# Conditioned transformer stack: attention, feed-forward, gMLP and latent attention

A Trainium2 kernel in Tile, and a series of changes to it. Each change is traced through the code, then its result is given.

The kernel carries 256 tokens of 2048 features, held transposed in `X`, through attention, feed-forward, gMLP and latent-attention stages whose gains and shifts come from conditioning vectors. Weights arrive by DMA in "raw" tiles; ScalarE and VectorE split them into a high and a low part, and TensorE sums three products per block in one PSUM bank. Activations live as split tiles or pairs in 36 slots of the tag "ab", with small temporaries under "t" and "pT". Past `sc1` and `sh1`, the conditioning columns are computed by a generator that `step` and `need` resume between the main products. Semaphores are generated from the recorded reads and writes of each tile, and a tile that finds no free slot waits until an earlier tile of its tag is released.

## The inputs

The reference program's inputs, by name, type and shape:

~~~text
x: float32 [1, 256, 2048]
c: float32 [1, 2048]
w_mod: float32 [1, 2048, 12288]
b_mod: float32 [1, 12288]
norm_attn: float32 [1, 2048]
w_in: float32 [1, 2048, 3664]
attn_sinks: float32 [1, 16]
kv_norm: float32 [1, 256]
w_uk: float32 [1, 16, 256, 64]
w_uv: float32 [1, 16, 256, 64]
rel_bias: float32 [32, 32]
w_out: float32 [1, 2048, 2048]
norm_ffn: float32 [1, 2048]
w_up: float32 [1, 2048, 11264]
conv_w: float32 [1, 3, 5632]
conv_b: float32 [1, 5632]
w_down: float32 [1, 5632, 2048]
norm_final: float32 [2048]
c_2: float32 [1, 2048]
ada_w_2: float32 [2, 2048, 6144]
ada_b_2: float32 [2, 6144]
norm_g_2: float32 [2, 2048]
a_w_in_2: float32 [1, 2048, 12288]
a_ln_g_2: float32 [1, 4096]
a_ln_b_2: float32 [1, 4096]
a_w_s_2: float32 [1, 16, 128, 128]
a_b_s_2: float32 [1, 16, 128]
a_w_out_2: float32 [1, 4096, 2048]
kv_ada_w_2: float32 [2048, 4096]
kv_ada_b_2: float32 [4096]
kv_norm_g_2: float32 [2048]
kv_w_dkv_2: float32 [2048, 576]
kv_g_kva_2: float32 [512]
kv_w_ukv_2: float32 [512, 4096]
kv_g_kn_2: float32 [128]
kv_g_kr_2: float32 [64]
b_w_in_2: float32 [1, 2048, 2560]
b_g_qa_2: float32 [1, 512]
b_w_uq_2: float32 [1, 512, 3072]
b_g_qn_2: float32 [1, 128]
b_g_qr_2: float32 [1, 64]
b_w_out_2: float32 [1, 2048, 2048]
~~~

## The kernel

This version passes the check below. Parts that the changes do not touch are left out, as marked.

~~~python
import math
from contextlib import ExitStack
import numpy as np
import concourse.bacc as bacc
import concourse.bass as bass
import concourse.tile as tile
from concourse import mybir
from concourse.bass_utils import run_bass_kernel_spmd
F32 = mybir.dt.float32
F32R = mybir.dt.float32r
BF16 = mybir.dt.bfloat16
I32 = mybir.dt.int32
AF = mybir.ActivationFunctionType
OP = mybir.AluOpType
AX = mybir.AxisListType
PSUM = bass.MemoryType.PSUM
DRAM = bass.MemoryType.DRAM
P = 128
T = 256
D = 2048
DB = D // P
FF = 5632
GW = 4096
EPS = 1e-6
NEG = -1e30
LOW = -3e38
QF = 11
QG = 8
SLOT = 520
LO = SLOT - T
SLOTS = 36
BUFS = {"t": 9, "pT": 5, "s": 3}
NRAW, NW = 5, 5
WOB = (0, 2)
NPRE, NMID, NF, NG = 3, 2, 6, 5
RP, RWA, RWB, RF, RG, RM = 1.0, 2.0, 1.0, 0.82, 0.5, 0.6
WA = 1024 + 256 + 128 + 128 + 80
LATE = (0, 200, 200)
PAIRS = [(j, 8 + j) for j in range(8)]
COLS = ["sc1", "g1"]
MODS = ["sc1", "sh1", "g1", "sc2", "sh2", "g2", "shA", "scA", "gA", "kvsh", "kvsc", "shB", "scB", "gB"]
def _blocks(w):
    k, n = w.shape
    return w.reshape(k // P, P, n // P, P).transpose(2, 1, 0, 3)
def _cols(v):
    return v.reshape(-1, P).T
def _layout(a):
    c = np.ascontiguousarray
    m = {}
    x = a["x"][0]
    m["xT"] = c(x.reshape(T, DB, P).transpose(2, 1, 0))
    wm, wa, wk = a["w_mod"][0], a["ada_w_2"], a["kv_ada_w_2"]
    bm, ba, bk = a["b_mod"][0], a["ada_b_2"], a["kv_ada_b_2"]
    def col(w, j):
        return w[..., j * D:(j + 1) * D]
    def at(m_, a_, k_):
        return {"sh1": col(m_, 0), "sc1": col(m_, 1), "g1": col(m_, 2), "sh2": col(m_, 3),
                "sc2": col(m_, 4), "g2": col(m_, 5), "shA": col(a_[0], 0), "scA": col(a_[0], 1),
                "gA": col(a_[0], 2), "kvsh": col(k_, 0), "kvsc": col(k_, 1), "shB": col(a_[1], 0),
                "scB": col(a_[1], 1), "gB": col(a_[1], 2)}
    ws, bs = at(wm, wa, wk), at(bm, ba, bk)
    m["w_cols"] = c(np.stack([ws[n].reshape(4, 4, P, 4, 512).transpose(3, 0, 2, 1, 4) for n in COLS])
                    ).reshape(len(COLS), 4, 4, P, 2048)
    m["wmods"] = c(np.stack([ws[n].reshape(D, DB, P).transpose(1, 2, 0) for n in MODS]))
    m["c_row"], m["c2_row"] = c(a["c"]), c(a["c_2"])
    parts, off, at_ = [], {}, 0
    def vec(name, v):
        nonlocal at_
        v = _cols(v)
        off[name] = at_
        at_ += v.shape[1]
        parts.append(v)
    vec("c", a["c"][0])
    for n in MODS:
        vec("b_" + n, bs[n])
    vec("norm_attn", a["norm_attn"][0])
    vec("norm_ffn", a["norm_ffn"][0])
# ... lines 78 to 131 left out
def _constants():
# ... lines 133 to 158 left out
    k["cosT"] = np.tile(cos.T, (4, 1))
    k["sinT"] = np.tile(sin.T, (4, 1))
# ... lines 161 to 166 left out
class Build:
    def __init__(self, ctx, nc, tc, ap, off, out):
        self.ctx, self.nc, self.tc, self.ap, self.off, self.out = ctx, nc, tc, ap, off, out
        pool = lambda name, **kw: ctx.enter_context(tc.tile_pool(name=name, **kw))
# ... lines 171 to 180 left out
    def bank(self):
        return self.ps.tile([P, 512], F32, name="bank", tag="bank")
    def tmp(self, tag="t", shape=(P, T), dt=F32, bufs=None):
        return self.tp.tile(list(shape), dt, name=tag, tag=tag, bufs=BUFS.get(tag, bufs))
    def act(self):
        return self.ab.tile([P, SLOT], F32R, name="act", tag="ab")
    def pair(self):
        return self.ab.tile([P, 2, T], F32, name="pair", tag="ab")
    def vec(self, name, j=0, n=1):
        o = self.off[name] + j
        return self.vecs[:, o:o + n]
    def load_const(self, name):
        src = self.ap[name]
        t = self.con.tile(list(src.shape), F32, name="k_" + name)
        self.nc.sync.dma_start(t, src)
        return t
    def evac(self, out, in_, scale=1.0, which=None):
        if which is None:
            self.flip ^= 1
            which = self.flip
        if which:
            self.nc.scalar.activation(out, in_, AF.Copy, scale=scale)
        elif scale == 1.0:
            self.nc.vector.tensor_copy(out, in_)
        else:
            self.nc.vector.tensor_scalar(out, in_, scale, None, op0=OP.mult)
    def split(self, src, turned=False):
        ab = self.act()
        hi, lo = ab[:, :T], ab[:, LO:]
# ... lines 210 to 213 left out
        return ab
    def rsqrt(self, ss, n, scale, more=None):
        nc = self.nc
        x = self.tmp("rs_x", (P, n))
        if more is None:
            nc.vector.tensor_scalar(x, ss, scale, EPS, op0=OP.mult, op1=OP.add)
        else:
            nc.vector.scalar_tensor_tensor(x, ss, scale, more, op0=OP.mult, op1=OP.add)
        h = self.tmp("rs_h", (P, n), I32)
        nc.vector.tensor_scalar(h, x.bitcast(I32), 1, None, op0=OP.arith_shift_right)
        y = self.tmp("rs_i", (P, n), I32)
        nc.vector.tensor_scalar(y, h, -1.0, float(0x5F3759DF), op0=OP.mult, op1=OP.add)
        y = y.bitcast(F32)
        for it in range(3):
            a = self.tmp("rs_a", (P, n))
            nc.vector.scalar_tensor_tensor(a, y, -0.5, x, op0=OP.mult, op1=OP.mult)
            b = self.tmp("rs_b", (P, n))
            nc.vector.tensor_mul(b, a, y)
            z = self.tmp("rs_y", (P, n), bufs=4)
            nc.vector.scalar_tensor_tensor(z, b, 1.5, y, op0=OP.add, op1=OP.mult)
            y = z
        return y
    def diagonal(self, r):
        diag = self.tmp("t", (P, 2, P))
        for tb in range(2):
            self.chain = self.nc.vector.tensor_scalar(diag[:, tb], self.ident, r[:, tb:tb + 1], None, op0=OP.mult).ins
        return diag
    def row(self, diag):
        ps = self.bank()
        self.nc.tensor.matmul(ps[:, :T], self.ones, diag.rearrange("p a b -> p (a b)"), start=True, stop=True)
        out = self.tmp("row", (P, T), bufs=2)
        self.nc.scalar.copy(out, ps[:, :T])
        return out
    def token_sums(self, acc, n=P):
        ps = self.bank()
        for tb in range(2):
            self.nc.tensor.matmul(ps[:, tb:tb + 1], acc[:n, tb * P:(tb + 1) * P], self.ones[:n, :1],
                                  start=True, stop=True)
        return ps[:, :2]
    def add_square(self, acc, src, first, scale=1.0):
        if first:
            self.nc.scalar.activation(acc, src, AF.Square, scale=scale)
# ... lines 256 to 259 left out
    def load(self, src, n=2048):
        raw = self.wp.tile([P, 2048], F32, name="raw", tag="raw", bufs=NRAW)
        self.nc.sync.dma_start(raw[:, :n], src)
        return raw
    def parts(self, raw, lo, hi):
        nc, n = self.nc, hi - lo
        h = self.wp.tile([P, 1024], F32R, name="wh", tag="wh", bufs=NW)
        l = self.wp.tile([P, 1024], F32R, name="wl", tag="wl", bufs=NW)
        nc.scalar.activation(h[:, :n], raw[:, lo:hi], AF.Copy)
        nc.vector.tensor_sub(l[:, :n], raw[:, lo:hi], h[:, :n].bitcast(F32))
        return h, l
    def product(self, ps, hl, xs, first=True, last=True, width=P, ext=0):
        mm = self.nc.tensor.matmul
        h, l = hl
        n = T + ext
        for k, x in enumerate(xs):
            s = slice(k * width, (k + 1) * width)
            mm(ps[:, :n], h[:, s], x[:, :n], start=first and k == 0, stop=False)
            mm(ps[:, :T], h[:, s], x[:, LO:], start=False, stop=False)
            mm(ps[:, :n], l[:, s], x[:, :n], start=False, stop=last and k == len(xs) - 1)
    def weights(self, src, kt, rate):
        raw = self.load(src, kt * P)
        hl = [self.parts(raw, k * P, min(k + 8, kt) * P) for k in range(0, kt, 8)]
        self.step(rate)
        return hl
    def multiplied(self, hl, xs, ext=0):
        ps = self.bank()
        for i, part in enumerate(hl):
            self.product(ps, part, xs[8 * i:8 * i + 8], i == 0, i == len(hl) - 1, ext=ext)
        return ps
    def block(self, src, xs, rate, ext=0):
        return self.multiplied(self.weights(src, len(xs), rate), xs, ext)
    def opening(self, src, n, sums, roots, rest):
        w = [self.weights(src(i), DB, 0) for i in range(NPRE)]
        out = [self.multiplied(w[0], self.xg, 2)]
        diag = self.diagonal(roots(sums()))
        out += [self.multiplied(w[i], self.xg, 2) for i in range(1, NMID)]
        R = self.row(diag)
        out += [self.multiplied(w[i], self.xg, 2) for i in range(NMID, NPRE)]
        with self.tc.issue_after(self.chain):
            rest(0, R)
            for i in range(NPRE, n):
                out.append(self.block(src(i), self.xg, 0, 2))
                rest(i - 2, R)
        return out, R
    def half_blocks(self, src, xs, rate, whole=None, between=None):
        raw = self.load(src)
        out = []
        for e in range(2):
            ps = self.bank()
            if whole is None:
                self.product(ps, self.parts(raw, e * 1024, e * 1024 + 1024), xs)
            else:
                for k, x in enumerate(whole):
                    self.nc.tensor.matmul(ps[:, :T], raw[:, e * 1024 + k * P:e * 1024 + k * P + P], x,
                                          start=k == 0, stop=k == 7)
            out.append(ps[:, :T])
            if e == 0 and between is not None:
                between()
        self.step(rate)
        return out
    def token_product(self, banks, hl, xs, width, k0, kt):
        mm = self.nc.tensor.matmul
        h, l = hl
        for kk, x in enumerate(xs):
            s = slice(kk * width, (kk + 1) * width)
            k = k0 + kk
            for tb in range(2):
                xh, xl = x[:, tb * P:(tb + 1) * P], x[:, LO + tb * P:LO + (tb + 1) * P]
                ps = banks[tb][:, :width]
                mm(ps, xh, h[:, s], start=k == 0, stop=False)
                mm(ps, xh, l[:, s], start=False, stop=False)
                mm(ps, xl, h[:, s], start=False, stop=k == kt - 1)
    def token_block(self, srcs, xs, width, rate):
        banks = [self.bank(), self.bank()]
        k = 0
        for src in srcs:
            raw = self.load(src, 4 * width)
            for j in range(2):
                hl = self.parts(raw, j * 2 * width, (j + 1) * 2 * width)
                self.token_product(banks, hl, xs[k:k + 2], width, k, len(xs))
                k += 2
            self.step(rate)
        return banks
    def mod_tile(self, name):
        if name not in self.mod:
            self.mod[name] = [self.con.tile([P, DB], F32, name="m_" + name), 0]
        return self.mod[name][0]
    def mod_part(self, name, j):
        i = MODS.index(name)
        src = "c_row" if i < 6 else "c2_row"
        if self.c_src != src:
            self.c_src = src
            self.c_all = self.wp.tile([P, D], F32, name="c_all", tag="c_all", bufs=1)
            if i < 6:
                self.nc.sync.dma_start(self.c_all[:1], self.ap[src])
                for q in range(4):
                    s = slice(q * 512, q * 512 + 512)
                    ps = self.bank()
                    self.nc.tensor.matmul(ps, self.ones[:1], self.c_all[:1, s], start=True, stop=True)
                    self.nc.scalar.activation(self.c_all[:, s], ps, AF.Silu)
            else:
                self.nc.sync.dma_start(self.c_all, self.ap[src].to_broadcast((P, D)))
                self.nc.scalar.activation(self.c_all, self.c_all, AF.Silu)
        raw = self.wp.tile([P, D], F32, name="mraw", tag="raw", bufs=NRAW)
        self.nc.sync.dma_start(raw, self.ap["wmods"][i, j])
        out = self.mod_tile(name)
        with self.tc.high_priority(offset=-self.late):
            self.nc.vector.tensor_tensor_reduce(out=raw, in0=raw, in1=self.c_all, scale=1.0,
                                                scalar=self.vec("b_" + name, j), op0=OP.mult, op1=OP.add,
                                                accum_out=out[:, j:j + 1])
        self.mod[name][1] += 1
    def mod_cols(self, name, q):
        nc = self.nc
        bank = self.bank()
        for i in range(4):
            raw = self.load(self.ap["w_cols"][COLS.index(name), q, i])
            for e in range(4):
                nc.tensor.matmul(bank[32 * e:32 * e + 32], self.cact[:, 4 * i + e], raw[:, e * 512:e * 512 + 512],
                                 start=i == 0, stop=i == 3)
            if i < 3:
                yield
        line = self.pair().rearrange("p a b -> p (a b)")
        nc.scalar.copy(line, bank)
        ps = self.bank()
        for b in range(4):
            nc.tensor.matmul(ps[:, b:b + 1], line[:, b * P:(b + 1) * P], self.ones[:, :1], start=True, stop=True)
        s = slice(4 * q, 4 * q + 4)
        nc.vector.tensor_add(self.mod_tile(name)[:, s], ps[:, :4], self.vec("b_" + name, 4 * q, 4))
        self.mod[name][1] += 4
        yield
    def mod_rest(self):
        for name in MODS[2:]:
            if name in COLS:
                for q in range(4):
                    yield from self.mod_cols(name, q)
            else:
                for j in range(DB):
                    self.mod_part(name, j)
                    yield
    def step(self, rate):
        self.credit += rate
        while self.credit >= 1.0:
            self.credit -= 1.0
            next(self.bg, None)
    def need(self, name):
        while name not in self.mod or self.mod[name][1] < DB:
            next(self.bg)
        return self.mod[name][0]
    def gain(self, g, sc, name):
        out = self.con.tile([P, sc.shape[1]], F32, name=name)
        self.nc.vector.scalar_tensor_tensor(out, sc, 1.0, g, op0=OP.add, op1=OP.mult)
        return out
    def modulated(self, R, gain, shift, blocks, whole=None):
        xs = []
        for a in blocks:
            t = self.tmp()
            self.nc.vector.tensor_mul(t, self.X[:, a], R)
            if whole is None:
                f = self.tmp()
            else:
                if a % 2 == 0:
                    two = self.pair()
                f = two[:, a % 2]
                whole.append(f)
            self.nc.scalar.activation(f, t, AF.Identity, bias=shift[:, a:a + 1], scale=gain[:, a:a + 1])
            xs.append(self.split(f))
        return xs
# ... lines 428 to 448 left out
    def norm_root(self, blocks, feats):
        acc = self.tmp("nacc", bufs=1)
        for i, b in enumerate(blocks):
            self.add_square(acc[:b.shape[0]], b, i == 0)
        return self.rsqrt(self.token_sums(acc, blocks[0].shape[0]), 2, 1.0 / feats)
    def normed(self, blocks, root, gain):
        R = self.row(self.diagonal(root))
        xs = []
        for i, b in enumerate(blocks):
            f = self.tmp()
            self.nc.vector.scalar_tensor_tensor(f, b, gain[:, i:i + 1], R, op0=OP.mult, op1=OP.mult)
            xs.append(self.split(f))
        return xs
# ... lines 462 to 478 left out
    def transposed(self, src, which=1):
# ... lines 480 to 484 left out
        return out
    def values(self, ps, pT, v0, v1):
        mm = self.nc.tensor.matmul
        mm(ps[:, :T], v0, pT[:, :T], start=True, stop=False)
        mm(ps[:, P:T], v1, pT[:, T:3 * P], start=False, stop=True)
    def attend(self, heads, q, kk, vv, h0, step, mask, sinks, whole):
# ... lines 491 to 523 left out
        yield
        ps_o = self.bank()
        mm = nc.tensor.matmul
        for r in range(2):
            mm(ps_o[r * 64:r * 64 + 64, :T], vv(r, 0), pTs[r][:, :T], start=True, stop=False)
        for r in range(2):
            mm(ps_o[r * 64:r * 64 + 64, P:T], vv(r, 1), pTs[r][:, T:3 * P], start=False, stop=True)
        if whole is not None:
            self.nc.scalar.copy(_turned(whole), _two(ps_o[:, :T]))
        yield self.split(ps_o[:, :T], turned=True)
    def setup(self):
        nc = self.nc
        self.vecs = self.load_const("vecs")
        self.ones = self.con.tile([P, P], F32, name="ones")
        nc.vector.memset(self.ones, 1.0)
        self.cact = self.con.tile([P, DB, 32], F32, name="cact")
        nc.vector.memset(self.cact, 0.0)
        nc.scalar.activation(self.cact[:, :, 0], self.vec("c", 0, DB), AF.Silu)
        self.c_src = None
        self.X = self.con.tile([P, DB, T], F32, name="X")
        self.acc = self.con.tile([P, T], F32, name="ssacc")
        a = self.mod_cols("sc1", 0)
        for q in range(4):
            next(a)
            self.mod_part("sh1", q)
            if q == 0:
                nc.sync.dma_start(self.X, self.ap["xT"])
                self.ident = self.load_const("ident")
            if q == 1:
                ss = self.bank()
                for k in range(DB):
                    sq = self.tmp()
                    nc.scalar.activation(sq, self.X[:, k], AF.Square)
                    for tb in range(2):
                        nc.tensor.matmul(ss[:, tb:tb + 1], sq[:, tb * P:(tb + 1) * P], self.ones[:, :1],
                                         start=k == 0 and tb == 0, stop=k == DB - 1 and tb == 1)
                self.R = self.row(self.diagonal(self.rsqrt(ss[:, :2], 2, 1.0 / D)))
        self.bg = self.mod_rest()
        self.identb = self.con.tile([P, P], BF16, name="identb")
        nc.vector.tensor_copy(self.identb, self.ident)
    def tables(self, pool):
        nc = self.nc
        self.causal = pool.tile([P, 384], F32, name="causal")
        nc.sync.dma_start(self.causal, self.ap["causal"])
        self.sinks = pool.tile([P, 16], F32, name="sinks")
        nc.sync.dma_start(self.sinks, self.ap["sinks"].to_broadcast((P, 16)))
        onehot, bneg, rel = (self.tmp("pT", (32, n)) for n in (384, 384, 32))
        for t, n in ((onehot, "onehot"), (bneg, "bneg"), (rel, "rel_bias")):
            nc.sync.dma_start(t, self.ap[n])
        ps = self.bank()
        nc.tensor.matmul(ps[:32, :384], rel, onehot, start=True, stop=True)
        bt = self.tmp("pT", (32, 384))
        nc.vector.tensor_add(bt, ps[:32, :384], bneg)
        self.bias = self.dr.tile([32, 384], F32, name="bias")
        nc.sync.dma_start(self.bias, bt)
    def first_attention(self):
        nc, ap = self.nc, self.ap
        with self.tc.tile_pool(name="pa", bufs=1, reuse_waits="tile") as pool:
            isc = 64 ** -0.5 * 16 ** -0.5
            rate = RP
            gain = self.con.tile([P, DB], F32, name="gg1")
            xs = []
            def modulated(blocks):
                s = slice(blocks[0], blocks[-1] + 1)
                nc.vector.scalar_tensor_tensor(gain[:, s], self.mod_tile("sc1")[:, s], 1.0,
                                               self.vec("norm_attn", blocks[0], len(blocks)), op0=OP.add, op1=OP.mult)
                xs.extend(self.modulated(self.R, gain, self.mod_tile("sh1"), blocks))
            sums = [self.bank() for _ in range(7)]
            def tile_of(k):
                raw = self.load(ap["w_a"][k], WA)
                x = xs[k]
                hl = [self.parts(raw, 0, 1024), self.parts(raw, 1024, WA)]
                for i in (12, *range(12)):
                    h, l = hl[i // 8]
                    n = 80 if i == 12 else P
                    s = slice(i % 8 * P, i % 8 * P + n)
                    ps = sums[i // 2][:n, i % 2 * T:i % 2 * T + T]
                    mm = nc.tensor.matmul
                    mm(ps, h[:, s], x[:, :T], start=k == 0 and i % 2 == 0, stop=False)
                    mm(ps, h[:, s], x[:, LO:], start=False, stop=False)
                    mm(ps, l[:, s], x[:, :T], start=False, stop=k == DB - 1 and (i % 2 == 1 or i == 12))
            modulated(range(4))
            a = self.mod_cols("sc1", 1)
            for k in range(4):
                tile_of(k)
                next(a)
                self.mod_part("sh1", 4 + k)
            modulated(range(4, 8))
            self.tables(pool)
            done = 4
            for k in range(8, DB):
                self.mod_part("sc1", k)
                self.mod_part("sh1", k)
                modulated(range(k, k + 1))
                for _ in range(2):
                    if done < k:
                        tile_of(done)
                        done += 1
            tile_of(DB - 1)
            keys = self.pair()
            kiT = keys[:, 0]
            ps = sums[6]
            nc.scalar.copy(kiT[:64], ps[:64, :T])
            nc.scalar.copy(kiT[64:], ps[:64, :T])
            wiT = self.tmp("t", (16, T))
            nc.scalar.activation(_turned(wiT), _two(ps[64:80, :T]), AF.Copy, scale=isc)
            def taken(i, turned):
                out = self.pair()
                o, ps = out.rearrange("p e t -> p (e t)"), sums[i]
                if turned:
                    o, ps = (z.rearrange("p (a b) -> p a b", a=4) for z in (o, ps))
                    o = o[:, :, ::-1]
                nc.scalar.copy(o, ps)
                return out
            qis = [taken(i, True) for i in range(4)]
            kv = taken(5, False)
            ckv = taken(4, False)
            ps = self.bank()
            wi = pool.tile([P, 2, 16], F32, name="wi")
            for tb in range(2):
# ... lines 644 to 656 left out
            idx = pool.tile([P, 384], F32, name="idx")
            def index(i, qi):
                for e in range(2):
                    for r, ps in enumerate(self.scores(qi[:, e], kiT)):
                        d = self.tmp("pT", (P, 384))
                        nc.scalar.activation(d, ps[:, :384], AF.Relu)
                        h = 4 * i + 2 * e + r
                        for b, (o, n) in enumerate(((0, P), (P, T))):
                            src = self.causal if h == 0 else idx
                            nc.vector.scalar_tensor_tensor(idx[:, o:o + n], d[:, o:o + n], wi[:, b, h:h + 1],
                                                           src[:, o:o + n], op0=OP.mult, op1=OP.add)
            va = pool.tile([P, 2, P], F32, name="va")
# ... lines 669 to 672 left out
            work = [idx, pool.tile([P, 384], F32, name="idx2")]
# ... lines 674 to 687 left out
            def first(j):
                g = self.attend(PAIRS[j], q_pairs[j // 2][:, j % 2], kv[:, 0], lambda r, tb: va[:, tb, r * 64:r * 64 + 64],
                                j, 8, None, self.sinks, None)
                next(g)
                return g
            def second(j):
                g = self.attend((2 * j, 2 * j + 1), q_pairs[4 + j // 2][:, j % 2], kh[j // 2][:, j % 2],
                                lambda r, tb: vh[j // 2][:, tb, (j % 2) * P + r * 64:(j % 2) * P + r * 64 + 64],
                                16 + 2 * j, 1, penb, None, whole(j))
                next(g)
                return g
            def values():
                raw = self.load(ap["w_uv"])
                hl = [self.parts(raw, k * 1024, k * 1024 + 1024) for k in range(2)]
                vh.extend(self.pair() for _ in range(4))
                for cb in range(2):
                    s = slice(cb * 512, cb * 512 + 512)
                    banks = [self.bank(), self.bank()]
                    for k in range(2):
                        self.token_product(banks, [x[:, s] for x in hl[k]], cs[k:k + 1], 512, k, 2)
                    for tb in range(2):
                        for e in range(2):
                            self.evac(vh[2 * cb + e][:, tb], banks[tb][:, e * T:e * T + T], which=1)
            def keys_of(half):
                raw = self.load(ap["w_uk"][:, half * 1024:half * 1024 + 1024], 1024)
                hl = self.parts(raw, 0, 1024)
                for i in range(2):
                    kh.append(self.pair())
                    for e in range(2):
                        ps = self.bank()
                        o = (2 * i + e) * T
                        self.product(ps, [x[:, o:o + T] for x in hl], cs)
                        self.evac(kh[-1][:, e], ps[:, :T], which=1)
            gens = []
            for n in range(16):
                p = n - 5
                query(n, (lambda: next(gens[p])) if 0 <= p < 8 else None)
                if 0 <= p < 8:
                    mix.append(next(gens[p]))
                if n < 4:
                    index(n, qis[n])
                elif n < 8:
                    top(2 * n - 8)
                    top(2 * n - 7)
                if n == 4:
                    root = self.norm_root([ckv[:, 0], ckv[:, 1]], 256)
                if n == 13:
                    cs = self.normed([ckv[:, 0], ckv[:, 1]], root, self.vec("kvnorm", 0, 2))
                if n == 8:
                    pen = work[1]
                    nc.vector.tensor_scalar(pen, idx, LOW / 2, NEG, op0=OP.is_gt, op1=OP.mult)
                    penb = pool.tile([P, 384], BF16, name="penb")
                    nc.vector.tensor_add(penb, pen, self.causal)
                if 3 <= n < 11:
                    gens.append(first(n - 3))
            keys_of(0)
            gens.append(second(0))
            values()
            gens.append(second(1))
            keys_of(1)
            g1 = self.need("g1")
            rate = RWA
            for j in range(8):
                turn = lambda: next(gens[8 + j])
                for e, ps in enumerate(self.half_blocks(ap["w_out"][0, j], mix, rate, between=turn)):
                    self.residual(2 * j + e, ps, g1)
                mix_b.append(next(gens[8 + j]))
                if j < 6:
                    gens.append(second(j + 2))
        rate = RWB
        gg = self.gain(self.vec("norm_ffn", 0, DB), self.need("sc2"), "gg2")
        xg = []
        for j in range(8):
            for e, ps in enumerate(self.half_blocks(ap["w_out"][1, j], mix_b, rate, pairs if j in WOB else None)):
                b = 2 * j + e
                self.residual(b, ps, g1)
                xg.append(self.scaled(b, gg))
                self.add_square(self.acc, self.X[:, b], b == 0)
        self.gg, self.xg = gg, xg
    def ffn(self):
        nc, ap = self.nc, self.ap
# ... lines 769 to 800 left out
        for q in range(4):
            g2 = self.need("g2")
            if q == 3:
                gA = self.gain(self.vec("nA", 0, DB), self.need("scA"), "ggA0")
                gg = self.con.tile([P, DB], F32, name="ggA")
# ... lines 806 to 815 left out
    def gmlp(self):
# ... lines 817 to 819 left out
        with self.tc.tile_pool(name="pg", bufs=1, reuse_waits="tile") as pool:
# ... lines 821 to 823 left out
            def roots(sums):
                s1e = self.tmp("g_s", (P, 2), bufs=1)
                nc.vector.tensor_scalar(s1e, sums[0], EPS / D, EPS * EPS, op0=OP.mult, op1=OP.add)
                return self.rsqrt(sums[1], 2, 1.0 / D, s1e)
            def sums():
                both.extend((self.token_sums(self.acc), self.token_sums(self.acc2)))
                return both
# ... lines 831 to 841 left out
            st = pool.tile([P, 2, 8, 6], F32, name="st")
            for cg in range(8):
                banks = self.token_block([ap["w_v"][cg, kc] for kc in range(4)], xs, 512, rate)
                for tb in range(2):
                    v[tb, cg] = self.ab.tile([P, 512], F32, name="v", tag="ab")
# ... lines 847 to 853 left out
            ag = pool.tile([P, 2, 2], F32, name="ag")
# ... lines 855 to 867 left out
            def gates(q):
                n = QG // 2
                wst = pool.tile([P, n, P], F32, name="wst", tag="wst", bufs=2)
# ... lines 871 to 873 left out
                bs = pool.tile([P, n, P], F32, name="bs", tag="bs")
# ... lines 875 to 925 left out
    def head_roots(self, src, n, width):
        nc = self.nc
        ss = self.tmp("hn_s", (P, 2, n))
        for tb in range(2):
            sq = self.ab.tile([P, n * width], F32, name="sq", tag="ab")
# ... lines 931 to 933 left out
    def mla(self):
        nc, ap = self.nc, self.ap
        mm = nc.tensor.matmul
        rate = RM
        with self.tc.tile_pool(name="pm", bufs=1, reuse_waits="tile") as pool:
            kvsh = self.need("kvsh")
            self.shifts(self.xg, kvsh)
            shB = self.need("shB")
            gB = self.gain(self.vec("nB", 0, DB), self.need("scB"), "ggB")
            xs = []
            first, R = self.opening(lambda i: ap["w_dkv"][i], 5, lambda: self.token_sums(self.acc),
                                    lambda ss: self.rsqrt(ss, 2, 1.0 / D),
                                    lambda i, R: xs.extend(self.modulated(R, gB, shB, range(8 * i, min(DB, 8 * i + 8)))))
            two = [self.pair(), self.pair()]
            raw_c = [two[i // 2][:, i % 2] for i in range(4)]
            for i in range(4):
                self.finish(raw_c[i], first[i], R, AF.Identity)
            kr = self.pair()[:, 0]
            self.finish(kr, first[4], R, AF.Identity)
            two = [self.pair(), self.pair()]
            raw_q = [two[i // 2][:, i % 2] for i in range(4)]
            for i in range(4):
                self.evac(raw_q[i], self.block(ap["w_bin"][i], xs, rate)[:, :T])
                if i == 0:
                    root_c = self.norm_root(raw_c, 512)
                if i == 1:
                    ck = self.normed(raw_c, root_c, self.vec("kva", 0, 4))
                if i == 2:
                    root_k = self.norm_root([kr[:64]], 64)
            zs = {}
            def gate(i):
                if i % 2 == 0:
                    zs[i // 2] = self.pair()
                ps = self.block(ap["w_bin"][4 + i], xs, rate)
                nc.scalar.activation(zs[i // 2][:, i % 2], ps[:, :T], AF.Silu)
            def fill(n):
                for _ in range(n):
                    next(more, None)
            def gates():
                for i in range(16):
                    gate(i)
                    yield
            more = gates()
            fill(1)
            root_q = self.norm_root(raw_q, 512)
            Rk = self.row(self.diagonal(root_k))
            fill(1)
            trib = pool.tile([P, P], BF16, name="trib")
            tri = self.tmp("t", (P, P))
            nc.sync.dma_start(tri, ap["tri"])
            nc.vector.tensor_copy(trib, tri)
            kn = self.tmp()
            nc.vector.scalar_tensor_tensor(kn, kr, self.vec("gkr"), Rk, op0=OP.mult, op1=OP.mult)
            rot, cosT, sinT = (self.tmp("t", (P, n)) for n in (P, T, T))
            for t, n in ((rot, "rot"), (cosT, "cosT"), (sinT, "sinT")):
                nc.sync.dma_start(t, ap[n])
            ps = self.bank()
            mm(ps[:, :T], rot, kn, start=True, stop=True)
            t1 = self.tmp()
            nc.vector.tensor_mul(t1, ps[:, :T], sinT)
            nc.vector.tensor_mul(kn, kn, cosT)
            krT = pool.tile([P, T], F32, name="krT")
            nc.vector.tensor_add(krT, t1, kn)
            cq = self.normed(raw_q, root_q, self.vec("gqa", 0, 4))
            cs = self.tmp("t", (P, 2, 64))
            nc.sync.dma_start(cs.rearrange("p a b -> p (a b)"), ap["cs"])
            g = self.tmp("t", (P, 64))
            nc.sync.dma_start(g, ap["g_qr"].to_broadcast((P, 64)))
            rc = pool.tile([P, 2, 64], F32, name="rc")
            rsn = pool.tile([P, 2, 64], F32, name="rsn")
# ... lines 1004 to 1008 left out
            def keys(c4):
                banks = self.token_block([ap["w_ukv"][c4]], ck, 512, rate)
                rn = self.head_roots(lambda tb: banks[tb], 4, P)
                kk = self.wp.tile([P, 2, 4, P], F32, name="kk", tag="c_all", bufs=1)
                for tb in range(2):
                    nc.vector.tensor_mul(kk[:, tb], banks[tb].rearrange("p (a b) -> p a b", a=4),
                                         rn[:, tb * 4:tb * 4 + 4].unsqueeze(2).to_broadcast([P, 4, P]))
                yield
                kT = [self.pair(), self.pair()]
                for tb in range(2):
                    ps = self.bank()
                    for h in range(4):
                        nc.tensor.transpose(ps[:, h * P:(h + 1) * P], kk[:, tb, h], self.ident)
                    for half in range(2):
                        nc.scalar.activation(kT[half][:, :, tb * P:(tb + 1) * P], _two(ps[:, half * T:half * T + T]),
                                             AF.Copy, scale=self.vec("gkn"))
                yield kT
            def values(c4):
                banks = self.token_block([ap["w_ukv"][4 + c4]], ck, 512, rate)
                vv = [self.pair(), self.pair()]
                for tb in range(2):
                    for half in range(2):
                        self.evac(vv[half][:, tb], banks[tb][:, half * T:half * T + T])
                return vv
            scale = (128 + 64) ** -0.5
            def queries(g):
                banks = self.token_block([ap["w_uq"][g]], cq, 384, rate)
                rn = self.head_roots(lambda tb: banks[tb][:, :T], 2, P)
                rr = self.head_roots(lambda tb: banks[tb][:, T:384], 2, 64)
                both = []
                for tb in range(2):
                    qn = self.tmp("pT", (P, 384))
                    both.append(qn)
                    nc.vector.tensor_mul(_two(qn[:, :T]), _two(banks[tb][:, :T]),
                                         rn[:, tb * 2:tb * 2 + 2].unsqueeze(2).to_broadcast([P, 2, P]))
                    x = self.tmp("t", (P, 2, 64))
                    nc.vector.tensor_mul(x, _two(banks[tb][:, T:384]),
                                         rr[:, tb * 2:tb * 2 + 2].unsqueeze(2).to_broadcast([P, 2, 64]))
                    ro = _two(qn[:, T:384])
                    nc.vector.tensor_mul(ro, x, rc[:, tb].unsqueeze(1).to_broadcast([P, 2, 64]))
                    y = self.tmp("t", (P, 2, 64))
                    for s in range(2):
                        nc.vector.tensor_mul(y[:, :, s * 32:s * 32 + 32], x[:, :, 32 - s * 32:64 - s * 32],
                                             rsn[:, tb, s * 32:s * 32 + 32].unsqueeze(1).to_broadcast([P, 2, 32]))
                    nc.vector.tensor_add(ro, ro, y)
                yield
                qT = self.pair()
                qr = pool.tile([P, T], F32, name="qr", tag="qr", bufs=2)
                for tb in range(2):
                    ps = self.bank()
                    for i in range(3):
                        nc.tensor.transpose(ps[:, i * P:(i + 1) * P], both[tb][:, i * P:(i + 1) * P], self.ident)
                    nc.scalar.activation(qT[:, :, tb * P:(tb + 1) * P], _two(ps[:, :T]), AF.Copy, scale=self.vec("gqn"))
                    nc.scalar.copy(qr[:, tb * P:(tb + 1) * P], ps[:, T:384])
                yield qT, qr
            def weights(qT, qr, kT):
                s = self.tmp("s", (P, 2, 384))
                m3 = self.tmp("b_m3", (P, 2, 3))
                pss = [self.bank(), self.bank()]
                for r, ps in enumerate(pss):
                    q_, k_ = qT[:, r], kT[:, r]
                    mm(ps[:, :P], q_[:, :P], k_[:, :P], start=True, stop=False)
                    mm(ps[:, P:384], q_[:, P:], k_, start=False, stop=False)
                    mm(ps[:, :P], self.identb, trib, start=False, stop=False)
                    mm(ps[:, T:384], self.identb, trib, start=False, stop=False)
                for part in range(2):
                    for r, ps in enumerate(pss):
                        rows = slice(r * 64, r * 64 + 64)
                        if part == 0:
                            mm(ps[:, :P], qr[rows, :P], krT[rows, :P], start=False, stop=False)
                        else:
                            mm(ps[:, P:384], qr[rows, P:], krT[rows, :], start=False, stop=True)
                for r, ps in enumerate(pss):
                    nc.vector.tensor_reduce(m3[:, r], ps[:, :384].rearrange("p (a b) -> p a b", a=3), axis=AX.X, op=OP.max)
                nm = self.tmp("b_nm", (P, 2, 2))
                nc.vector.tensor_max(m3[:, :, 1:2], m3[:, :, 1:2], m3[:, :, 2:3])
                nc.vector.tensor_scalar(nm, m3[:, :, :2], -scale, None, op0=OP.mult)
                sums = self.tmp("b_s", (P, 2, 2))
                for r in range(2):
                    for i, (o, n) in enumerate(((0, P), (P, T))):
                        nc.scalar.activation(s[:, r, o:o + n], pss[r][:, o:o + n], AF.Exp, bias=nm[:, r, i:i + 1],
                                             scale=scale, accum_out=sums[:, r, i:i + 1])
                rec = self.tmp("b_r", (P, 2, 2))
                nc.vector.reciprocal(rec, sums)
                for r in range(2):
                    for i, (o, n) in enumerate(((0, P), (P, T))):
                        nc.vector.tensor_scalar(s[:, r, o:o + n], s[:, r, o:o + n], rec[:, r, i:i + 1], None, op0=OP.mult)
                return s
            def outputs(g, s, vv):
# ... lines 1098 to 1100 left out
                for r in range(2):
# ... lines 1102 to 1104 left out
                    nc.vector.tensor_mul(y, ps, zs[g][:, r])
                    ys.append(self.split(y))
                yield ys
            def project(half, b2, ys, gB):
                for e, ps in enumerate(self.half_blocks(ap["w_bo"][half, b2], ys, rate)):
                    b = 2 * b2 + e
                    self.residual(b, ps, gB)
                    if half == 1:
                        nc.sync.dma_start(self.out[b], self.X[:, b])
            def projects():
                for b2 in range(8):
                    project(0, b2, ys, gB)
                    yield
            ys, ys2 = [], []
            gB = self.need("gB")
            k1, q1 = keys(0), queries(0)
            next(k1)
            next(q1)
            vv = values(0)
            fill(1)
            kT = next(k1)
            q = next(q1)
            for g in range(8):
                if g == 4:
                    more = projects()
                s = weights(*q, kT[g])
                o = outputs(g, s, vv[g])
                if g < 7:
                    q1 = queries(g + 1)
                    next(q1)
                fill(2 if g < 4 else 1)
                if g % 2 == 1 and g < 7:
                    k1 = keys(g // 2 + 1)
                    next(k1)
                    vv += values(g // 2 + 1)
                else:
                    fill(1)
                next(o)
                if g < 4 or g == 5:
                    fill(1)
                if g < 7:
                    if g % 2 == 1:
                        kT += next(k1)
                    q = next(q1)
                (ys if g < 4 else ys2).extend(next(o))
            for b2 in range(8):
                project(1, b2, ys2, gB)
# ... lines 1152 to 1163 left out
def build(arrays, off, upto=99):
    nc = bacc.Bacc("TRN2", target_bir_lowering=False, num_devices=1, dynamic_dma_scratch_size=1024)
    ap = {n: nc.dram_tensor(f"in_{n}_dram", v.shape, mybir.dt.from_np(v.dtype), kind="ExternalInput").ap()
          for n, v in arrays.items()}
    out = nc.dram_tensor("out_0_dram", (DB, P, T), F32, kind="ExternalOutput").ap()
# ... lines 1169 to 1179 left out
~~~

## The check

Each version is built for the chip and then run in the instruction-level simulator with its race detector on. The run must end, and the outputs must be finite and agree with the reference within bounds. A version can fail by a data race (a PSUM bank conflict among them), a semaphore race, a deadlock, NaN or inf, wrong values, a read of memory that it has not written, or a refusal by the build. The simulator fills memory that was never written with NaN and refuses most reads of bytes that still belong to an earlier tile. Tile gives a tile its slot at its first write; tiles of one tag take their slots in the order in which the code first writes them, while other ready work may be reordered; a deadlock over slots is found when the kernel is built.

## Change 1, to the kernel above

This one passes the check and is taken as given; a later change starts from it.

~~~diff
--- before.py
+++ after.py
@@ -345,22 +345,24 @@
         if name not in self.mod:
             self.mod[name] = [self.con.tile([P, DB], F32, name="m_" + name), 0]
         return self.mod[name][0]
+    def condition(self, src):
+        if self.c_src == src:
+            return
+        self.c_src = src
+        self.c_all = self.wp.tile([P, D], F32, name="c_all", tag="c_all", bufs=1)
+        if src == "c_row":
+            self.nc.sync.dma_start(self.c_all[:1], self.ap[src])
+            for q in range(4):
+                s = slice(q * 512, q * 512 + 512)
+                ps = self.bank()
+                self.nc.tensor.matmul(ps, self.ones[:1], self.c_all[:1, s], start=True, stop=True)
+                self.nc.scalar.activation(self.c_all[:, s], ps, AF.Silu)
+        else:
+            self.nc.sync.dma_start(self.c_all, self.ap[src].to_broadcast((P, D)))
+            self.nc.scalar.activation(self.c_all, self.c_all, AF.Silu)
     def mod_part(self, name, j):
         i = MODS.index(name)
-        src = "c_row" if i < 6 else "c2_row"
-        if self.c_src != src:
-            self.c_src = src
-            self.c_all = self.wp.tile([P, D], F32, name="c_all", tag="c_all", bufs=1)
-            if i < 6:
-                self.nc.sync.dma_start(self.c_all[:1], self.ap[src])
-                for q in range(4):
-                    s = slice(q * 512, q * 512 + 512)
-                    ps = self.bank()
-                    self.nc.tensor.matmul(ps, self.ones[:1], self.c_all[:1, s], start=True, stop=True)
-                    self.nc.scalar.activation(self.c_all[:, s], ps, AF.Silu)
-            else:
-                self.nc.sync.dma_start(self.c_all, self.ap[src].to_broadcast((P, D)))
-                self.nc.scalar.activation(self.c_all, self.c_all, AF.Silu)
+        self.condition("c_row" if i < 6 else "c2_row")
         raw = self.wp.tile([P, D], F32, name="mraw", tag="raw", bufs=NRAW)
         self.nc.sync.dma_start(raw, self.ap["wmods"][i, j])
         out = self.mod_tile(name)
~~~

## Change 2, on top of change 1

This one passes the check and is taken as given; later changes start from it.

~~~diff
--- before.py
+++ after.py
@@ -33,7 +33,7 @@
 NRAW, NW = 5, 5
 WOB = (0, 2)
 NPRE, NMID, NF, NG = 3, 2, 6, 5
-RP, RWA, RWB, RF, RG, RM = 1.0, 2.0, 1.0, 0.82, 0.5, 0.6
+RP, RWA, RWB, RF, RG, RM = 1.8, 1.25, 1.25, 0.82, 0.5, 0.6
 WA = 1024 + 256 + 128 + 128 + 80
 LATE = (0, 200, 200)
 PAIRS = [(j, 8 + j) for j in range(8)]
@@ -59,8 +59,8 @@
                 "gA": col(a_[0], 2), "kvsh": col(k_, 0), "kvsc": col(k_, 1), "shB": col(a_[1], 0),
                 "scB": col(a_[1], 1), "gB": col(a_[1], 2)}
     ws, bs = at(wm, wa, wk), at(bm, ba, bk)
-    m["w_cols"] = c(np.stack([ws[n].reshape(4, 4, P, 4, 512).transpose(3, 0, 2, 1, 4) for n in COLS])
-                    ).reshape(len(COLS), 4, 4, P, 2048)
+    m["w_cols"] = c(np.stack([ws[n].reshape(2, 8, P, 8, T).transpose(3, 0, 2, 1, 4) for n in COLS])
+                    ).reshape(len(COLS), 8, 2, P, 2048)
     m["wmods"] = c(np.stack([ws[n].reshape(D, DB, P).transpose(1, 2, 0) for n in MODS]))
     m["c_row"], m["c2_row"] = c(a["c"]), c(a["c_2"])
     parts, off, at_ = [], {}, 0
@@ -374,27 +374,34 @@
     def mod_cols(self, name, q):
         nc = self.nc
         bank = self.bank()
-        for i in range(4):
+        for i in range(2):
             raw = self.load(self.ap["w_cols"][COLS.index(name), q, i])
-            for e in range(4):
-                nc.tensor.matmul(bank[32 * e:32 * e + 32], self.cact[:, 4 * i + e], raw[:, e * 512:e * 512 + 512],
-                                 start=i == 0, stop=i == 3)
-            if i < 3:
+            for e in range(8):
+                r = 32 * (e % 4)
+                nc.tensor.matmul(bank[r:r + 32, :T], self.cact[:, 8 * i + e], raw[:, e * T:e * T + T],
+                                 start=i == 0 and e < 4, stop=i == 1 and e >= 4)
+            if i == 0:
                 yield
-        line = self.pair().rearrange("p a b -> p (a b)")
-        nc.scalar.copy(line, bank)
+        line = self.tmp()
+        nc.scalar.copy(line, bank[:, :T])
+        yield
         ps = self.bank()
-        for b in range(4):
+        for b in range(2):
             nc.tensor.matmul(ps[:, b:b + 1], line[:, b * P:(b + 1) * P], self.ones[:, :1], start=True, stop=True)
-        s = slice(4 * q, 4 * q + 4)
-        nc.vector.tensor_add(self.mod_tile(name)[:, s], ps[:, :4], self.vec("b_" + name, 4 * q, 4))
-        self.mod[name][1] += 4
+        s = slice(2 * q, 2 * q + 2)
+        nc.vector.tensor_add(self.mod_tile(name)[:, s], ps[:, :2], self.vec("b_" + name, 2 * q, 2))
+        self.mod[name][1] += 2
         yield
     def mod_rest(self):
         for name in MODS[2:]:
             if name in COLS:
-                for q in range(4):
-                    yield from self.mod_cols(name, q)
+                for q in range(8):
+                    if q % 2:
+                        yield from self.mod_cols(name, q)
+                    else:
+                        for j in (2 * q, 2 * q + 1):
+                            self.mod_part(name, j)
+                            yield
             else:
                 for j in range(DB):
                     self.mod_part(name, j)
@@ -544,22 +551,21 @@
         self.c_src = None
         self.X = self.con.tile([P, DB, T], F32, name="X")
         self.acc = self.con.tile([P, T], F32, name="ssacc")
+        self.condition("c_row")
         a = self.mod_cols("sc1", 0)
-        for q in range(4):
+        self.ident = self.load_const("ident")
+        for e in range(2):
+            nc.sync.dma_start(self.X[:, 8 * e:8 * e + 8], self.ap["xT"][:, 8 * e:8 * e + 8])
+            sq = self.wp.tile([P, 8, T], F32, name="sq8", tag="raw", bufs=NRAW)
+            nc.scalar.activation(sq, self.X[:, 8 * e:8 * e + 8], AF.Square)
+            acc = self.acc if e == 0 else self.tmp()
+            nc.vector.tensor_reduce(acc, sq.rearrange("p a t -> p t a"), axis=AX.X, op=OP.add)
+        nc.vector.tensor_add(self.acc, self.acc, acc)
+        self.R = self.row(self.diagonal(self.rsqrt(self.token_sums(self.acc), 2, 1.0 / D)))
+        for q in range(2):
             next(a)
             self.mod_part("sh1", q)
-            if q == 0:
-                nc.sync.dma_start(self.X, self.ap["xT"])
-                self.ident = self.load_const("ident")
-            if q == 1:
-                ss = self.bank()
-                for k in range(DB):
-                    sq = self.tmp()
-                    nc.scalar.activation(sq, self.X[:, k], AF.Square)
-                    for tb in range(2):
-                        nc.tensor.matmul(ss[:, tb:tb + 1], sq[:, tb * P:(tb + 1) * P], self.ones[:, :1],
-                                         start=k == 0 and tb == 0, stop=k == DB - 1 and tb == 1)
-                self.R = self.row(self.diagonal(self.rsqrt(ss[:, :2], 2, 1.0 / D)))
+        next(a, None)
         self.bg = self.mod_rest()
         self.identb = self.con.tile([P, P], BF16, name="identb")
         nc.vector.tensor_copy(self.identb, self.ident)
@@ -604,24 +610,21 @@
                     mm(ps, h[:, s], x[:, :T], start=k == 0 and i % 2 == 0, stop=False)
                     mm(ps, h[:, s], x[:, LO:], start=False, stop=False)
                     mm(ps, l[:, s], x[:, :T], start=False, stop=k == DB - 1 and (i % 2 == 1 or i == 12))
-            modulated(range(4))
-            a = self.mod_cols("sc1", 1)
-            for k in range(4):
-                tile_of(k)
-                next(a)
-                self.mod_part("sh1", 4 + k)
-            modulated(range(4, 8))
-            self.tables(pool)
-            done = 4
-            for k in range(8, DB):
-                self.mod_part("sc1", k)
-                self.mod_part("sh1", k)
-                modulated(range(k, k + 1))
-                for _ in range(2):
-                    if done < k:
-                        tile_of(done)
-                        done += 1
-            tile_of(DB - 1)
+            modulated(range(2))
+            for q in range(8):
+                if q < 7:
+                    a = self.mod_cols("sc1", q + 1)
+                    next(a)
+                    self.mod_part("sh1", 2 * q + 2)
+                tile_of(2 * q)
+                if q < 7:
+                    next(a)
+                    next(a, None)
+                    self.mod_part("sh1", 2 * q + 3)
+                    modulated(range(2 * q + 2, 2 * q + 4))
+                tile_of(2 * q + 1)
+                if q == 5:
+                    self.tables(pool)
             keys = self.pair()
             kiT = keys[:, 0]
             ps = sums[6]
~~~

## Change 3, on top of change 2

~~~diff
--- before.py
+++ after.py
@@ -32,7 +32,7 @@
 BUFS = {"t": 9, "pT": 5, "s": 3}
 NRAW, NW = 5, 5
 WOB = (0, 2)
-NPRE, NMID, NF, NG = 3, 2, 6, 5
+NPRE, NF, NG = 3, 6, 5
 RP, RWA, RWB, RF, RG, RM = 1.8, 1.25, 1.25, 0.82, 0.5, 0.6
 WA = 1024 + 256 + 128 + 128 + 80
 LATE = (0, 200, 200)
@@ -291,11 +291,14 @@
         return self.multiplied(self.weights(src, len(xs), rate), xs, ext)
     def opening(self, src, n, sums, roots, rest):
         w = [self.weights(src(i), DB, 0) for i in range(NPRE)]
-        out = [self.multiplied(w[0], self.xg, 2)]
+        out = [self.bank() for _ in range(2)]
+        self.product(out[0], w[0][0], self.xg[:8], True, False, ext=2)
         diag = self.diagonal(roots(sums()))
-        out += [self.multiplied(w[i], self.xg, 2) for i in range(1, NMID)]
+        self.product(out[0], w[0][1], self.xg[8:], False, True, ext=2)
+        self.product(out[1], w[1][0], self.xg[:8], True, False, ext=2)
         R = self.row(diag)
-        out += [self.multiplied(w[i], self.xg, 2) for i in range(NMID, NPRE)]
+        self.product(out[1], w[1][1], self.xg[8:], False, True, ext=2)
+        out += [self.multiplied(w[i], self.xg, 2) for i in range(2, NPRE)]
         with self.tc.issue_after(self.chain):
             rest(0, R)
             for i in range(NPRE, n):
@@ -391,7 +394,6 @@
         s = slice(2 * q, 2 * q + 2)
         nc.vector.tensor_add(self.mod_tile(name)[:, s], ps[:, :2], self.vec("b_" + name, 2 * q, 2))
         self.mod[name][1] += 2
-        yield
     def mod_rest(self):
         for name in MODS[2:]:
             if name in COLS:
@@ -582,8 +584,10 @@
         nc.tensor.matmul(ps[:32, :384], rel, onehot, start=True, stop=True)
         bt = self.tmp("pT", (32, 384))
         nc.vector.tensor_add(bt, ps[:32, :384], bneg)
+        return bt
+    def table_out(self, bt):
         self.bias = self.dr.tile([32, 384], F32, name="bias")
-        nc.sync.dma_start(self.bias, bt)
+        self.nc.sync.dma_start(self.bias, bt)
     def first_attention(self):
         nc, ap = self.nc, self.ap
         with self.tc.tile_pool(name="pa", bufs=1, reuse_waits="tile") as pool:
@@ -623,8 +627,10 @@
                     self.mod_part("sh1", 2 * q + 3)
                     modulated(range(2 * q + 2, 2 * q + 4))
                 tile_of(2 * q + 1)
-                if q == 5:
-                    self.tables(pool)
+                if q == 4:
+                    bt = self.tables(pool)
+                if q == 6:
+                    self.table_out(bt)
             keys = self.pair()
             kiT = keys[:, 0]
             ps = sums[6]
@@ -959,11 +965,11 @@
             raw_q = [two[i // 2][:, i % 2] for i in range(4)]
             for i in range(4):
                 self.evac(raw_q[i], self.block(ap["w_bin"][i], xs, rate)[:, :T])
-                if i == 0:
+                if i == 1:
                     root_c = self.norm_root(raw_c, 512)
-                if i == 1:
+                if i == 2:
                     ck = self.normed(raw_c, root_c, self.vec("kva", 0, 4))
-                if i == 2:
+                if i == 3:
                     root_k = self.norm_root([kr[:64]], 64)
             zs = {}
             def gate(i):
@@ -999,6 +1005,7 @@
             nc.vector.tensor_mul(kn, kn, cosT)
             krT = pool.tile([P, T], F32, name="krT")
             nc.vector.tensor_add(krT, t1, kn)
+            fill(1)
             cq = self.normed(raw_q, root_q, self.vec("gqa", 0, 4))
             cs = self.tmp("t", (P, 2, 64))
             nc.sync.dma_start(cs.rearrange("p a b -> p (a b)"), ap["cs"])
@@ -1128,6 +1135,7 @@
             vv = values(0)
             fill(1)
             kT = next(k1)
+            fill(1)
             q = next(q1)
             for g in range(8):
                 if g == 4:
@@ -1137,7 +1145,7 @@
                 if g < 7:
                     q1 = queries(g + 1)
                     next(q1)
-                fill(2 if g < 4 else 1)
+                fill(2 if g == 3 else 1)
                 if g % 2 == 1 and g < 7:
                     k1 = keys(g // 2 + 1)
                     next(k1)
~~~

The change splits the products in `opening`, drops the last yield of `mod_cols`, moves the table and norm steps, and respaces the `fill` calls in `mla`. Two things are to be checked: whether all sixteen gates run before `more` becomes `projects()` while their `zs` pairs fit the "ab" slots, and whether every caller of `mod_cols` still runs its closing `tensor_add`.

`gates()` yields sixteen times. `fill(1)` runs after `more = gates()`, after `Rk`, before `cq` and on both sides of `kT = next(k1)`: five. Trips 0 to 3 add 3, 2, 3 and 3, so gate 15 runs before `more = projects()`. `xs`, `ck` and `cq` hold 16 + 4 + 4 = 24 "ab" slots. Trip 1 ends with three `zs`, two `vv`, two `kT`, one `qT` and four `ys`: 36. In trip 2 `qT` finds 36 held and waits while the products of that trip's `outputs`, ahead of their splits, free `vv[2]` and `zs[2]`. Trip 2 ends with four, one, one, one and six: 37, but the next `weights(*q, kT[g])` asks for no "ab" tile and can run before the last `ys` split, releasing `kT[3]` and `qT`: 35. Gate 14 takes slot 36 for `zs[7]`. The `sq` and `vv` tiles of `keys(2)` and `values(2)`, which the code places before gate 15, then wait, but gate 15 asks for no new "ab" tile: it fills the other half of `zs[7]` and, as last reader of `xs`, returns 16.

`mod_cols` now pauses twice, and a third resume runs the `tensor_add`. `setup` and `first_attention` resume three times, the third by `next(a, None)`, which absorbs the end. In `mod_rest`, `yield from` runs the tail and moves on; `need("g1")` resumes until 16 columns are counted.

Verdict: it passes the check.

Result: the version passed the check.

## Change 4, on top of change 2

~~~diff
--- before.py
+++ after.py
@@ -32,7 +32,7 @@
 BUFS = {"t": 9, "pT": 5, "s": 3}
 NRAW, NW = 5, 5
 WOB = (0, 2)
-NPRE, NMID, NF, NG = 3, 2, 6, 5
+NPRE, NF, NG = 3, 6, 5
 RP, RWA, RWB, RF, RG, RM = 1.8, 1.25, 1.25, 0.82, 0.5, 0.6
 WA = 1024 + 256 + 128 + 128 + 80
 LATE = (0, 200, 200)
@@ -291,11 +291,14 @@
         return self.multiplied(self.weights(src, len(xs), rate), xs, ext)
     def opening(self, src, n, sums, roots, rest):
         w = [self.weights(src(i), DB, 0) for i in range(NPRE)]
-        out = [self.multiplied(w[0], self.xg, 2)]
+        out = [self.bank() for _ in range(2)]
+        self.product(out[0], w[0][0], self.xg[:8], True, False, ext=2)
         diag = self.diagonal(roots(sums()))
-        out += [self.multiplied(w[i], self.xg, 2) for i in range(1, NMID)]
+        self.product(out[0], w[0][1], self.xg[8:], False, True, ext=2)
+        self.product(out[1], w[1][0], self.xg[:8], True, False, ext=2)
         R = self.row(diag)
-        out += [self.multiplied(w[i], self.xg, 2) for i in range(NMID, NPRE)]
+        self.product(out[1], w[1][1], self.xg[8:], False, True, ext=2)
+        out += [self.multiplied(w[i], self.xg, 2) for i in range(2, NPRE)]
         with self.tc.issue_after(self.chain):
             rest(0, R)
             for i in range(NPRE, n):
@@ -391,7 +394,6 @@
         s = slice(2 * q, 2 * q + 2)
         nc.vector.tensor_add(self.mod_tile(name)[:, s], ps[:, :2], self.vec("b_" + name, 2 * q, 2))
         self.mod[name][1] += 2
-        yield
     def mod_rest(self):
         for name in MODS[2:]:
             if name in COLS:
@@ -582,8 +584,10 @@
         nc.tensor.matmul(ps[:32, :384], rel, onehot, start=True, stop=True)
         bt = self.tmp("pT", (32, 384))
         nc.vector.tensor_add(bt, ps[:32, :384], bneg)
+        return bt
+    def table_out(self, bt):
         self.bias = self.dr.tile([32, 384], F32, name="bias")
-        nc.sync.dma_start(self.bias, bt)
+        self.nc.sync.dma_start(self.bias, bt)
     def first_attention(self):
         nc, ap = self.nc, self.ap
         with self.tc.tile_pool(name="pa", bufs=1, reuse_waits="tile") as pool:
@@ -623,8 +627,10 @@
                     self.mod_part("sh1", 2 * q + 3)
                     modulated(range(2 * q + 2, 2 * q + 4))
                 tile_of(2 * q + 1)
-                if q == 5:
-                    self.tables(pool)
+                if q == 4:
+                    bt = self.tables(pool)
+                if q == 6:
+                    self.table_out(bt)
             keys = self.pair()
             kiT = keys[:, 0]
             ps = sums[6]
@@ -959,11 +965,11 @@
             raw_q = [two[i // 2][:, i % 2] for i in range(4)]
             for i in range(4):
                 self.evac(raw_q[i], self.block(ap["w_bin"][i], xs, rate)[:, :T])
-                if i == 0:
+                if i == 1:
                     root_c = self.norm_root(raw_c, 512)
-                if i == 1:
+                if i == 2:
                     ck = self.normed(raw_c, root_c, self.vec("kva", 0, 4))
-                if i == 2:
+                if i == 3:
                     root_k = self.norm_root([kr[:64]], 64)
             zs = {}
             def gate(i):
@@ -999,6 +1005,7 @@
             nc.vector.tensor_mul(kn, kn, cosT)
             krT = pool.tile([P, T], F32, name="krT")
             nc.vector.tensor_add(krT, t1, kn)
+            fill(1)
             cq = self.normed(raw_q, root_q, self.vec("gqa", 0, 4))
             cs = self.tmp("t", (P, 2, 64))
             nc.sync.dma_start(cs.rearrange("p a b -> p (a b)"), ap["cs"])
~~~

The change splits the products in `opening`, drops the last yield of `mod_cols`, moves the table and norm steps, and adds one `fill(1)` before `cq` in `mla`. Two things are to be checked: whether the two halves of each split product accumulate in one bank, and whether the `zs` pairs, drawn one gate sooner, fit the 36 "ab" slots beside `xs`, `kT`, `vv` and `ys`.

`self.product(out[0], w[0][0], self.xg[:8], True, False, ext=2)` starts on its first matmul and sets no stop; the call with `self.xg[8:], False, True` sets no start and stops on its last. `token_sums` runs between them, and `row` between the halves of `out[1]`, each in its own `bank()` tile of 512 fp32 columns. The Trainium skill's page "PSUM — Partial Sum Buffer" confines a start's clearing to its own 2 KiB bank, so both halves add up.

Four fills before the loop run gates 0 to 3; trips 0 to 2 add 4, 3 and 4, and trip 3 runs gate 15. `xs`, `ck` and `cq` hold 24 slots. Trip 1 leaves four `zs`, two `vv`, two `kT`, one `qT` and four `ys`: 37. Trip 2 leaves five, one, one, one and six: 38. In each trip a tile (`qT` in trip 1, `zs[7]` in trip 2) finds 36 held and waits while the products of `outputs`, ahead of their splits, free one `vv` and one `zs`. The next `weights(*q, kT[g])` asks for no "ab" tile and can run before the `ys` splits that still wait, one in trip 1 and two in trip 2, releasing one `kT` and the `qT`: 35 and 36. In trip 3 the `sq` tiles of `queries(4)` then wait, but gate 15 asks for no new "ab" tile: it fills the half of `zs[7]` already held, and `xs` returns 16 slots.

Verdict: it passes the check.

Result: the version passed the check.

## Change 5, on top of change 2

~~~diff
--- before.py
+++ after.py
@@ -32,7 +32,7 @@
 BUFS = {"t": 9, "pT": 5, "s": 3}
 NRAW, NW = 5, 5
 WOB = (0, 2)
-NPRE, NMID, NF, NG = 3, 2, 6, 5
+NPRE, NF, NG = 3, 6, 5
 RP, RWA, RWB, RF, RG, RM = 1.8, 1.25, 1.25, 0.82, 0.5, 0.6
 WA = 1024 + 256 + 128 + 128 + 80
 LATE = (0, 200, 200)
@@ -291,11 +291,14 @@
         return self.multiplied(self.weights(src, len(xs), rate), xs, ext)
     def opening(self, src, n, sums, roots, rest):
         w = [self.weights(src(i), DB, 0) for i in range(NPRE)]
-        out = [self.multiplied(w[0], self.xg, 2)]
+        out = [self.bank() for _ in range(2)]
+        self.product(out[0], w[0][0], self.xg[:8], True, False, ext=2)
         diag = self.diagonal(roots(sums()))
-        out += [self.multiplied(w[i], self.xg, 2) for i in range(1, NMID)]
+        self.product(out[0], w[0][1], self.xg[8:], False, True, ext=2)
+        self.product(out[1], w[1][0], self.xg[:8], True, False, ext=2)
         R = self.row(diag)
-        out += [self.multiplied(w[i], self.xg, 2) for i in range(NMID, NPRE)]
+        self.product(out[1], w[1][1], self.xg[8:], False, True, ext=2)
+        out += [self.multiplied(w[i], self.xg, 2) for i in range(2, NPRE)]
         with self.tc.issue_after(self.chain):
             rest(0, R)
             for i in range(NPRE, n):
@@ -391,7 +394,6 @@
         s = slice(2 * q, 2 * q + 2)
         nc.vector.tensor_add(self.mod_tile(name)[:, s], ps[:, :2], self.vec("b_" + name, 2 * q, 2))
         self.mod[name][1] += 2
-        yield
     def mod_rest(self):
         for name in MODS[2:]:
             if name in COLS:
@@ -582,8 +584,10 @@
         nc.tensor.matmul(ps[:32, :384], rel, onehot, start=True, stop=True)
         bt = self.tmp("pT", (32, 384))
         nc.vector.tensor_add(bt, ps[:32, :384], bneg)
+        return bt
+    def table_out(self, bt):
         self.bias = self.dr.tile([32, 384], F32, name="bias")
-        nc.sync.dma_start(self.bias, bt)
+        self.nc.sync.dma_start(self.bias, bt)
     def first_attention(self):
         nc, ap = self.nc, self.ap
         with self.tc.tile_pool(name="pa", bufs=1, reuse_waits="tile") as pool:
@@ -619,12 +623,13 @@
                 tile_of(2 * q)
                 if q < 7:
                     next(a)
-                    next(a, None)
                     self.mod_part("sh1", 2 * q + 3)
                     modulated(range(2 * q + 2, 2 * q + 4))
                 tile_of(2 * q + 1)
-                if q == 5:
-                    self.tables(pool)
+                if q == 4:
+                    bt = self.tables(pool)
+                if q == 6:
+                    self.table_out(bt)
             keys = self.pair()
             kiT = keys[:, 0]
             ps = sums[6]
@@ -959,11 +964,11 @@
             raw_q = [two[i // 2][:, i % 2] for i in range(4)]
             for i in range(4):
                 self.evac(raw_q[i], self.block(ap["w_bin"][i], xs, rate)[:, :T])
-                if i == 0:
+                if i == 1:
                     root_c = self.norm_root(raw_c, 512)
-                if i == 1:
+                if i == 2:
                     ck = self.normed(raw_c, root_c, self.vec("kva", 0, 4))
-                if i == 2:
+                if i == 3:
                     root_k = self.norm_root([kr[:64]], 64)
             zs = {}
             def gate(i):
@@ -999,6 +1004,7 @@
             nc.vector.tensor_mul(kn, kn, cosT)
             krT = pool.tile([P, T], F32, name="krT")
             nc.vector.tensor_add(krT, t1, kn)
+            fill(1)
             cq = self.normed(raw_q, root_q, self.vec("gqa", 0, 4))
             cs = self.tmp("t", (P, 2, 64))
             nc.sync.dma_start(cs.rearrange("p a b -> p (a b)"), ap["cs"])
@@ -1128,6 +1134,7 @@
             vv = values(0)
             fill(1)
             kT = next(k1)
+            fill(1)
             q = next(q1)
             for g in range(8):
                 if g == 4:
@@ -1137,7 +1144,7 @@
                 if g < 7:
                     q1 = queries(g + 1)
                     next(q1)
-                fill(2 if g < 4 else 1)
+                fill(2 if g == 3 else 1)
                 if g % 2 == 1 and g < 7:
                     k1 = keys(g // 2 + 1)
                     next(k1)
~~~

The change splits `opening`'s products, drops `mod_cols`'s last yield and one `next(a, None)` in `first_attention`, moves the table and norm steps, and respaces the `fill` calls. Two things are to be checked: whether the remaining `next(a)` calls carry `mod_cols` through the `tensor_add` that writes the `sc1` columns `modulated` reads, and whether all sixteen gates run before `more` becomes `projects()`.

With its last yield gone, `mod_cols` pauses at two points: after the matmuls of `i == 0` and after `nc.scalar.copy(line, bank[:, :T])`. The sums over `line` and the `tensor_add` into `self.mod_tile(name)[:, s]` stand behind the second pause and need a third resume. `setup` resumes its generator three times, so `sc1` columns 0 and 1 are written and `modulated(range(2))` reads them. In `first_attention` each generator gets one `next(a)` before `tile_of(2 * q)` and one after it, and no third. `mod_rest` starts at `MODS[2:]` and never touches `sc1`. At `q == 0`, `modulated(range(2, 4))` runs `scalar_tensor_tensor` on columns 2 and 3 of `self.mod_tile("sc1")`, which no instruction has written.

The gates are complete: five `fill(1)` calls stand before the loop in `mla`, and trips 0 to 3 add 3, 2, 3 and 3, sixteen before `more = projects()`. The read of the `sc1` tile comes far earlier, in the first stage, and takes unwritten memory into `gain`.

Verdict: it reads memory that it has not written, or goes out of bounds.

Result: the version read memory that it had not written, or went out of bounds.

~~~text
RuntimeError: Attempt to read data for sbuf tensor m_sc1_174 (id: 36) accessed memory that's uninitialized
~~~
